# A change to a kernel

A Trainium2 kernel in raw Bass. Each change is traced through the code before it is run; then its result is given, and at the end why.

## The inputs

From the reference program:

~~~python
D_MODEL = 1024
BATCH = 1
SEQ = 1024
DEPTH = 1
DEC_BATCH = 8
DEC_SEQ = 1
PAST_LEN = 8192
PAGE_SIZE = 128
GDN_HEAD_DIM = 128
GDN_WIDTH = D_MODEL // 2
GDN_HEADS = GDN_WIDTH // GDN_HEAD_DIM
GDN_CHUNK = 64
CONV_WIDTH = 4
S5_CH_PER_GROUP = 16
S5_WIDTH = D_MODEL - GDN_WIDTH
S5_GROUPS = S5_WIDTH // S5_CH_PER_GROUP
S5_STATE = 64
MIX_WIDTH = GDN_WIDTH + S5_WIDTH
QKV_WIDTH = 3 * GDN_WIDTH
IN_COLS = QKV_WIDTH + GDN_WIDTH + 2 * GDN_HEADS + S5_WIDTH
N_EXPERTS = 16
N_EXPERT_GROUPS = 4
EXPERTS_PER_GROUP = N_EXPERTS // N_EXPERT_GROUPS
TOP_K = 2
D_EXPERT = 256
NORM_EPS = 1e-6
kernel_name = 'hymba_gdn_s5_grouped_moe_step'
~~~

The reference program's inputs, by name, type and shape:

~~~text
x_prompt: float32 [1, 1024, 1024]
x_sample: float32 [8, 1, 1024]
c_prompt: float32 [1, 1024]
c_sample: float32 [8, 1024]
state_conv: float32 [1, 8, 3, 1536]
state_gdn: float32 [1, 8, 4, 128, 128]
state_s5_re: float32 [1, 8, 32, 64]
state_s5_im: float32 [1, 8, 32, 64]
norm1_g: float32 [1, 1024]
norm2_g: float32 [1, 1024]
w_ada: float32 [1, 1024, 6144]
b_ada: float32 [1, 6144]
w_in: float32 [1, 1024, 2568]
conv_w: float32 [1, 4, 1536]
a_log: float32 [1, 4]
dt_bias: float32 [1, 4]
gdn_norm_g: float32 [1, 128]
s5_lambda_re: float32 [1, 32, 64]
s5_lambda_im: float32 [1, 32, 64]
s5_log_dt: float32 [1, 32]
s5_b_re: float32 [1, 32, 64, 16]
s5_b_im: float32 [1, 32, 64, 16]
s5_c_re: float32 [1, 32, 16, 64]
s5_c_im: float32 [1, 32, 16, 64]
s5_d: float32 [1, 512]
s5_glu_w: float32 [1, 512, 512]
s5_glu_b: float32 [1, 512]
s5_norm_g: float32 [1, 512]
w_out: float32 [1, 1024, 1024]
w_router: float32 [1024, 16]
b_router: float32 [16]
w_gate: float32 [1, 16, 1024, 256]
w_up: float32 [1, 16, 1024, 256]
w_down: float32 [1, 16, 256, 1024]
final_g: float32 [1024]
~~~

## The kernel

This version passes the check below. Parts that the changes do not touch are left out, as marked.

~~~python
from contextlib import ExitStack
import concourse.bass as bass
from concourse import mybir
ALU = mybir.AluOpType
ACT = mybir.ActivationFunctionType
AX = mybir.AxisListType
F32 = mybir.dt.float32
I32 = mybir.dt.int32
U32 = mybir.dt.uint32
P = 128
D = 1024
KD = D // P
SEQ = 1024
NT = SEQ // P
DEC = 8
T = SEQ + DEC
HEADS = 4
GW = 512
QKV = 3 * GW
MQ = QKV // P
CW = 4
GROUPS = 32
CH = 16
# ... lines 24 to 28 left out
EPS = 1e-6
SEG = T // 3
PI2 = 6.283185307179586
class Steps:
    def __init__(self, sem, at):
        self.sem, self.at, self.n = sem, at, 0
    def did(self, ins, name=None):
        ins.then_inc(self.sem, 1)
        self.n += 1
        if name is not None:
            self.at[name] = self.n
    def wait(self, eng, name):
        eng.wait_ge(self.sem, self.at.get(name, 1))
    def drain(self, eng):
        if self.n:
            eng.wait_ge(self.sem, self.n)
def emit(nc, A, O, marks):
    ctx = ExitStack()
    def sem(name):
        return ctx.enter_context(nc.semaphore(name))
    def steps(name):
        return Steps(sem(name), marks.setdefault(name, {}))
    def dram(name, shape, dt=F32):
        return nc.dram_tensor(name, shape, dt, kind="Internal").ap()
    with ctx:
        sb = lambda name, shape, dt=F32: ctx.enter_context(nc.sbuf_tensor(name, shape, dt))
        ps = [ctx.enter_context(nc.psum_tensor(f"bank{i}", [P, 512], F32)) for i in range(8)]
        ident = sb("ident", [P, P])
        vecT = sb("vecT", [P, 117])
        modT = sb("modT", [P, 48, 9])
        hT = sb("hT", [P, KD, T])
        tail = sb("tail", [P, MQ, 3 + DEC])
        small = sb("small", [P, 64])
        cT = sb("cT", [P, KD, 9])
        B_ADA, N1G, N2G, CONVW, GNG, SNG = 0, 48, 56, 64, 112, 113
        def bc(ap, shape, axis=2):
            return ap.unsqueeze(axis).to_broadcast(shape)
        def room(flat):
            at = [0]
            def part(rows, *shape):
                size = 1
                for n in shape:
                    size *= n
                v = flat[0:rows, at[0]:at[0] + size]
                at[0] += size
                assert at[0] <= flat.shape[1]
                if len(shape) == 2:
                    v = v.rearrange("p (a b) -> p a b", b=shape[1])
                elif len(shape) == 3:
# ... lines 78 to 238 stand in the diff
        Vd = msb("Vd", [DEC, GW])
        NG = 8
        small_room = msb("small_room", [P, 3648])
        s5_room = room(small_room[:, :])
        D16 = s5_room(CH, GROUPS)
        Bb, B2 = s5_room(P, GROUPS, CH), s5_room(P, GROUPS, CH)
        Q1, Q2 = s5_room(P, 4, P), s5_room(P, 4, P)
        X0 = s5_room(P, GROUPS, DEC)
        J = s5_room(P, P)
        LC = s5_room(P, 2, GROUPS, LAGS + 1)
        LB = s5_room(P, 2, GROUPS, LAGS)
        rho, ph = s5_room(P, GROUPS), s5_room(P, 2, GROUPS)
        s5 = {n: A["s5_" + n][0] for n in ("lambda_re", "lambda_im", "log_dt", "b_re", "b_im", "c_re", "c_im", "d")}
# ... lines 252 to 260 stand in the diff
        big_up = msb("big_up", [P, P])
        bd = msb("bd", [P, 4, P])
        pick = msb("pick", [P, 8, 8])
        s2 = ctx.enter_context(ExitStack())
        w_ring = s2.enter_context(nc.sbuf_tensor("w_ring", [P, 2, KD, 512], F32))
        w_gates = s2.enter_context(nc.sbuf_tensor("w_gates", [P, KD, 8], F32))
        pre = s2.enter_context(nc.sbuf_tensor("pre", [P, 2, 3 + T], F32))
        convd = s2.enter_context(nc.sbuf_tensor("convd", [P, MQ, 3, DEC], F32))
        crows = s2.enter_context(nc.sbuf_tensor("crows", [3 * DEC, QKV], F32))
# ... lines 270 to 275 left out
        crow1, crow2 = scratch(P, 4, P), scratch(P, 4, P)
        x0row = scratch(P, 2, P)
        w4 = scratch(P, 12, GROUPS)
        gate_rows = scratch(8, T)
        s5_land, s5_x0, s5_c = sem("s5_land"), sem("s5_x0"), sem("s5_c")
        w_in_v = A["w_in"][0].rearrange("(k p) n -> p k n", p=P)
# ... lines 282 to 299 stand in the diff
                sp.dma_start(dtl[:, :], s5["log_dt"].unsqueeze(0).to_broadcast([P, GROUPS])).then_inc(s5_land, 16)
                sp.dma_start(drow[:, :], s5["d"].rearrange("(g c) -> g c", c=CH)).then_inc(s5_land, 16)
                b_re, b_im = (s5[n].rearrange("g p c -> p g c") for n in ("b_re", "b_im"))
                for dst, src in ((B1[0:ST], b_re), (B1[ST:P], b_im), (B2[0:ST], b_im), (B2[ST:P], b_re)):
                    sp.dma_start(dst, src).then_inc(s5_land, 16)
                c_re, c_im = (s5[n].rearrange("(q g) c p -> (g c) q p", q=4) for n in ("c_re", "c_im"))
                for dst, src in ((crow1[:, :, 0:ST], c_re), (crow1[:, :, ST:P], c_im), (crow2[:, :, 0:ST], c_im), (crow2[:, :, ST:P], c_re)):
                    sp.dma_start(dst, src).then_inc(s5_c, 16)
                for n, name in enumerate(("state_s5_re", "state_s5_im")):
                    sp.dma_start(x0row[:, :, n * ST:(n + 1) * ST], A[name][0].rearrange("(x b) g p -> (b g) x p", x=2)).then_inc(s5_x0, 16)
                dve.wait(sp, "newrows")
                sp.dma_start(O["conv_p"][0, 0], newrows[0:3, :]).then_inc(conv_out, 16)
                sp.dma_start(O["conv_s"][0, :, 2, :], newrows[3:11, :]).then_inc(conv_out, 16)
                sp.dma_start(O["conv_s"][0, :, 0:2, :], A["state_conv"][0, :, 1:3, :]).then_inc(conv_out, 16)
# ... lines 314 to 338 stand in the diff
                t.wait_ge(gate_land, 16)
                act.wait(t, f"pre{MQ - 2}")
                for x in range(3):
                    for k in range(KD):
                        mm = t.matmul(ps[x][0:8, 0:SEG], w_gates[:, k, :], hT[:, k, x * SEG:(x + 1) * SEG], start=(k == 0), stop=(k == KD - 1))
                pe.did(mm, "gate_rows")
                act.wait(t, f"pre{MQ - 1}")
                dve.wait(t, "conv_state")
# ... lines 347 to 355 left out
                for step in range(2):
                    q = 3 + step
                    t.wait_ge(w_land[q % 2], 16 * (q // 2 + 1))
                    for i in range(9):
# ... lines 360 to 373 left out
                        if b == 1:
                            dve.wait(t, "crow")
# ... lines 376 to 384 left out
                dve.wait(t, "gates")
                act.wait(t, "Q")
                for m in range(MQ):
                    dst = ps[4 + m // 4]
                    mm = t.transpose(dst[0:11, (m % 4) * P:(m % 4 + 1) * P], tail[:, m, :], ident[:, :])
# ... lines 390 to 397 stand in the diff
                        dve.wait(a, f"conv{m - 2}")
                    else:
                        pool.wait(a, "pad")
                    for s in range(3):
                        act.did(a.activation(pre[:, m % 2, 3 + s * SEG:3 + (s + 1) * SEG],
                                             ps[3 * (m % 2) + s][:, 0:SEG], ACT.Copy), f"pre{m}")
                    if m >= 1:
                        dve.wait(a, f"conv{m - 1}")
                        act.did(a.activation(qkvT[:, m - 1, :], qkvT[:, m - 1, :], ACT.Silu))
                dve.wait(a, f"conv{MQ - 1}")
# ... lines 408 to 410 left out
                for b in range(18):
# ... lines 412 to 418 left out
                    elif b == 3:
# ... lines 420 to 423 left out
                        act.did(a.activation(X0[:, :, :].rearrange("p g (x b) -> p x b g", x=2),
                                             ps[4][:, 0:256].rearrange("p (x b g) -> p x b g", x=2, b=4), ACT.Copy), "X0")
                    i, n = b % 9, P if b % 9 < NT else DEC
                    pe.wait(a, f"zu{b}")
                    if b < 9:
                        act.did(a.activation(Z[0:n, i, :], ps[b % 4][0:n, :], ACT.Silu), f"zu{b}")
                    elif i < NT:
                        act.did(a.activation(V[:, :, i, :], ps[b % 4][:, :].rearrange("p (g c) -> p g c", c=CH), ACT.Copy), f"zu{b}")
                    else:
# ... lines 433 to 441 stand in the diff
                pool.drain(g)
                pool.did(g.affine_select(out=J[:, :], in_=J[:, :], compare_op=ALU.not_equal, fill=-1.0, base=-ST,
                                         pattern=[[-1, P]], channel_multiplier=1))
                pool.drain(g)
                pool.did(g.affine_select(out=J[:, :], in_=J[:, :], compare_op=ALU.not_equal, fill=1.0, base=ST,
                                         pattern=[[-1, P]], channel_multiplier=1), "clear")
                pool.did(g.memset(pick[:, :, :], 0.0))
                pool.drain(g)
                pool.did(g.affine_select(out=pick[:, :, :], in_=pick[:, :, :], compare_op=ALU.not_equal, fill=1.0,
                                         base=0, pattern=[[1, 8], [-1, 8]], channel_multiplier=0))
# ... lines 452 to 456 left out
                pool.did(g.affine_select(out=upper[:, :], in_=upper[:, :], compare_op=ALU.is_ge, fill=0.0,
                                         base=0, pattern=[[1, P]], channel_multiplier=-1))
                pool.did(g.affine_select(out=neg_lo[:, :], in_=neg_lo[:, :], compare_op=ALU.is_ge, fill=-BIG,
                                         base=0, pattern=[[1, P]], channel_multiplier=-1))
                pool.did(g.affine_select(out=big_up[:, :], in_=big_up[:, :], compare_op=ALU.is_ge, fill=0.0,
                                         base=0, pattern=[[1, P]], channel_multiplier=-1))
                for j, b in enumerate((16, 32, 64)):
                    blocks = bd[:, j, :].rearrange("p (n b) -> p n b", b=b)
                    pool.drain(g)
                    pool.did(g.affine_select(out=blocks, in_=blocks, compare_op=ALU.is_ge, fill=0.0,
                                             base=0, pattern=[[-b, P // b], [0, b]], channel_multiplier=1))
                    pool.drain(g)
                    pool.did(g.affine_select(out=blocks, in_=blocks, compare_op=ALU.is_ge, fill=0.0,
                                             base=b - 1, pattern=[[b, P // b], [0, b]], channel_multiplier=-1))
                for j in (3, 2, 1):
                    pool.drain(g)
# ... lines 473 to 478 stand in the diff
                dve.drain(v)
                for m in range(MQ):
                    act.wait(v, f"pre{m}")
                    w = [vecT[:, CONVW + i * MQ + m:CONVW + i * MQ + m + 1] for i in range(CW)]
                    y, yd = qkvT[:, m, 0:SEQ], qkvT[:, m, SEQ:T]
                    dve.did(v.tensor_copy(tail[:, m, :], pre[:, m % 2, SEQ:3 + T]))
                    dve.did(v.tensor_scalar(yd, convd[:, m, 0, :], w[0], None, ALU.mult))
                    dve.did(v.tensor_scalar(y, pre[:, m % 2, 0:SEQ], w[0], None, ALU.mult))
# ... lines 487 to 506 left out
                dve.did(v.tensor_scalar(crow2[:, :, :], crow2[:, :, :], -1.0, None, ALU.mult), "crow")
# ... lines 508 to 569 left out
                pool.wait(v, "pad")
# ... lines 571 to 595 left out
        Y, vb, kTn, at, qg, kd = (hT[:, :, :].rearrange("p k t -> p (k t)")[:, n * 1024:(n + 1) * 1024]
# ... lines 597 to 599 left out
        S = t3("S", [P, HEADS, P])
        zland = sem("zland")
# ... lines 602 to 604 left out
        hp_land, s_out = sem("hp_land"), sem("gdn_out")
        pe, act, dve, pool = steps("s3_pe"), steps("s3_act"), steps("s3_dve"), steps("s3_pool")
        def chunk(m, c):
            return qkvT[:, m, c * P:(c + 1) * P]
        with nc.Block() as block:
            @block.sync
            def _(sp):
                sp.dma_start(hp[:, 0, :], A["dt_bias"][0:1, :].to_broadcast([P, HEADS])).then_inc(hp_land, 16)
                sp.dma_start(hp[:, 1, :], A["a_log"][0:1, :].to_broadcast([P, HEADS])).then_inc(hp_land, 16)
                pool.wait(sp, "zeros")
                for n in range(SLOTS // 2 + 2):
                    sp.dma_start(xs_d[n * 2 * P:(n + 1) * 2 * P, :].rearrange("(a p) d -> p a d", p=P),
                                 Og[:, 4:8, :].rearrange("p i n -> p (i n)").rearrange("p (a d) -> p a d", a=2)).then_inc(zland, 16)
                dve.wait(sp, "S7_1")
                sp.dma_start(O["gdn_p"][0, 0].rearrange("h k v -> k h v"), S[:, :, :]).then_inc(s_out, 16)
                sp.wait_ge(s_out, 16)
            @block.gpsimd
            def _(g):
# ... lines 623 to 626 left out
                for c in range(NT):
                    b = c % 2
                    for l in range(2):
# ... lines 630 to 636 left out
                        act.wait(g, f"D{c}_{l}")
# ... lines 638 to 641 left out
                    for k in range(1, 4):
                        for l in range(2):
                            if k > 1:
                                pe.wait(g, f"Z{k - 1}_{c}_{l}")
# ... lines 646 to 649 left out
            def _(t):
                for m in range(2 * HEADS):
                    (dve if m % 2 else act).wait(t, f"sq{m}")
# ... lines 653 to 664 left out
                def scan_step(c, l, step):
                    b = c % 2
                    bank = ps[6 + l]
                    for hh in range(2):
                        h = 2 * l + hh
                        lo, hi = bank[:, hh * P:(hh + 1) * P], bank[:, 256 + hh * P:256 + (hh + 1) * P]
# ... lines 671 to 691 left out
                for c in range(NT):
# ... lines 693 to 760 left out
                    for k in range(1, 4):
# ... lines 762 to 768 left out
                        for l in range(2):
                            act.wait(t, f"Z{k}_{c}_{l}")
                            if k == 1:
                                act.wait(t, f"X{c}_{l}")
# ... lines 773 to 784 left out
            def _(a):
# ... lines 786 to 810 left out
                def flat(x):
                    return x.rearrange("p h n -> p (h n)")
                for c in range(NT):
# ... lines 814 to 838 left out
                    for l in range(2):
                        pe.wait(a, f"X{c}_{l}")
                        act.did(a.activation(flat(Xi[:, l]), ps[3 * l + 1][:, 0:256], ACT.Copy), f"X{c}_{l}")
                    for k in range(1, 4):
                        for l in range(2):
                            pe.wait(a, f"Z{k}_{c}_{l}")
# ... lines 845 to 847 left out
            def _(v):
# ... lines 849 to 860 left out
                pe.wait(v, f"ss{2 * HEADS - 1}")
# ... lines 862 to 876 left out
                def scan_r(c):
                    if c >= 0:
                        for l in range(2):
                            pe.wait(v, f"ks{c}_{l}")
# ... lines 881 to 896 left out
                for c in range(NT):
# ... lines 898 to 911 left out
                    for l in range(2):
                        pe.wait(v, f"kk{c}_{l}")
                        act.wait(v, f"D{c}_{l}")
# ... lines 915 to 943 left out
        s_in_land = sem("gdn_state_in")
# ... lines 945 to 957 left out
        with nc.Block() as block:
            @block.sync
            def _(sp):
                for b in range(DEC):
                    sp.dma_start(Sd[:, b], A["state_gdn"][0, b].rearrange("h k v -> k h v")).then_inc(s_in_land, 16)
                for b in range(DEC):
                    dve.wait(sp, f"S{b}")
                    sp.dma_start(O["gdn_s"][0, b].rearrange("h k v -> k h v"), Sd[:, b]).then_inc(s_out, 16)
                sp.wait_ge(s_out, 16 * (1 + DEC))
            @block.gpsimd
            def _(g):
                pool.did(g.memset(d8, 1.0))
                pool.did(g.memset(ones8, 1.0))
                pool.drain(g)
                pool.did(g.affine_select(out=d8, in_=d8, compare_op=ALU.is_equal, fill=0.0, base=0,
                                         pattern=[[1, DEC], [-1, DEC]], channel_multiplier=0))
                pool.drain(g)
                for h in range(HEADS):
                    for col, m in ((kcol, HEADS + h), (qcol, h)):
                        pool.did(g.tensor_tensor(col[:, h], bc(qkvT[:, m, SEQ:T], [P, DEC, DEC]), d8, ALU.mult), "cols")
            @block.scalar
            def _(a):
                act.did(a.activation(ad, gg[0:DEC, NT, :], ACT.Exp), "ad")
                dve.wait(a, "ssq")
                act.did(a.activation(sp_t[:, 0, 0:NT], sp_t[:, 0, 0:NT], ACT.Sqrt), "rms")
                for i in range(9):
                    n = P if i < NT else DEC
                    if i == NT:
                        dve.wait(a, "ssq8")
                        act.did(a.activation(sp_t[0:DEC, 0, NT], sp_t[0:DEC, 0, NT], ACT.Sqrt), "rms8")
                    pe.wait(a, f"oT{i}")
                    act.did(a.activation(hT[:, 0:HEADS, i * P:i * P + n], ps[i % 4][:, :].rearrange("p (h n) -> p h n", h=HEADS)[:, :, 0:n],
                                         ACT.Copy, scale=vecT[:, GNG:GNG + 1]), f"oT{i}")
# ... lines 991 to 1032 left out
            def _(v):
# ... lines 1034 to 1037 left out
                def squares(tiles, n, name):
                    x = Og[0:n, tiles, :].rearrange("p i (h n) -> p i h n", h=HEADS)
                    y = sqv.rearrange("p i (h n) -> p i h n", h=HEADS) if n == P else sqd[0:n].unsqueeze(1)
                    ms = sp_t[0:n, 0, tiles, :]
# ... lines 1042 to 1061 left out
                pe.wait(v, "rows")
# ... lines 1063 to 1078 left out
                for b in range(DEC):
# ... lines 1080 to 1083 left out
                    if b == 0:
                        act.wait(v, "rms")
# ... lines 1086 to 1124 left out
        ada_col_land = [sem("ada_col_land0"), sem("ada_col_land1")]
        ada_row = z2[0:9, :, :].rearrange("p g n -> p (g n)")
        def load_ada(sp, c):
            sp.dma_start(ada_col[c % 2][:, :, :], w_ada[:, :, (4 + c) * 512:(5 + c) * 512]).then_inc(ada_col_land[c % 2], 16)
# ... lines 1129 to 1131 left out
        tt_land, s5_out = sem("tt_land"), sem("s5_out")
        pe, act, dve, pool = steps("s4_pe"), steps("s4_act"), steps("s4_dve"), steps("s4_pool")
        with nc.Block() as block:
# ... lines 1135 to 1156 left out
            def _(g):
# ... lines 1158 to 1180 left out
                for q in range(4):
                    gs, Es = slice(q * NG, (q + 1) * NG), Es2[:, q % 2]
                    for bnk in range(2):
                        dve.wait(g, f"rot{q}_{bnk}")
                        part = slice(4 * bnk, 4 * bnk + 4)
# ... lines 1186 to 1194 left out
            def _(t):
                pool.wait(t, "clear")
                for q in range(4):
# ... lines 1198 to 1233 left out
                    lo, hi = q * NG, (q + 1) * NG
# ... lines 1235 to 1276 left out
            def _(a):
                for q in range(4):
# ... lines 1279 to 1281 left out
                    for bnk in range(2):
                        src = ps[bnk][:, :].rearrange("p (g n) -> p g n", g=4)
                        part = slice(4 * bnk, 4 * bnk + 4)
# ... lines 1285 to 1312 left out
            def _(v):
# ... lines 1314 to 1319 left out
                def tables(q):
                    gs = slice(q * NG, (q + 1) * NG)
                    CL, CS, Ec, Es = CL2[:, q % 2], CS2[:, q % 2], Ec2[:, q % 2], Es2[:, q % 2]
                    def table(dst, tmp, lam, x, y, n, op, name, first=0):
                        shape = [P, NG, n, CH]
# ... lines 1325 to 1354 left out
                for q in range(4):
# ... lines 1356 to 1367 left out
                    for bnk in range(2):
                        part = slice(4 * bnk, 4 * bnk + 4)
                        src, turned = (ps[x + bnk][:, :].rearrange("p (g n) -> p g n", g=4) for x in (0, 2))
# ... lines 1371 to 1407 left out
            def _(sp):
                sp.dma_start(glu_w[:, :, :], A["s5_glu_w"][0].rearrange("(k p) n -> p k n", p=P)).then_inc(g_land, 16)
                sp.dma_start(glu_b[:, :], A["s5_glu_b"][0:1, :].to_broadcast([P, GW])).then_inc(g_land, 16)
                sp.dma_start(w_out[:, :, :], A["w_out"][0].rearrange("(k p) n -> p k n", p=P)).then_inc(land6, 16)
                sp.dma_start(X2[:, 0:NT, :], A["x_prompt"][0].rearrange("(i p) d -> p i d", p=P)).then_inc(land6, 16)
                sp.dma_start(X2[0:DEC, NT, :], A["x_sample"].rearrange("b o d -> (b o) d")).then_inc(land6, 16)
                sp.dma_start(w_r[:, :, :], A["w_router"].rearrange("(k p) e -> p k e", p=P)).then_inc(rland, 16)
                sp.dma_start(b_r[:, :], A["b_router"].unsqueeze(0).to_broadcast([P, EXPERTS])).then_inc(rland, 16)
# ... lines 1416 to 1474 left out
                dve.did(v.tensor_scalar(small[:, 10:19], small[:, 0:9], 1.0 / GW, EPS, ALU.mult, ALU.add), "ms")
# ... lines 1476 to 1525 left out
            def _(sp):
                pe.wait(sp, "mix8_1")
                for e in range(2):
                    load_gate_up(sp, e, e)
                    load_down(sp, e, e)
# ... lines 1531 to 1779 left out
        t7 = lambda name, shape: s7.enter_context(nc.sbuf_tensor(name, shape, F32))
        xin = [t7(f"xin{p}", [P, D]) for p in range(2)]
        xT = [t7(f"xT{p}", [P, KD, P]) for p in range(2)]
# ... lines 1783 to 1792 left out
        def pairs(eng, body, tail=None):
# ... lines 1794 to 1802 left out
            def _(sp):
                with sp.Fori(1, EXPERTS // 2) as it:
                    for b in range(2):
                        done = sp.value_load(exp_t[0:1, bass.ds(it * 2 + (b - 1), 1)], min_val=1, max_val=SLOTS)
                        sp.wait_ge(gu_ps, done)
                        load_gate_up(sp, it * 2 + b, b)
                        sp.wait_ge(dn_ps, done)
                        load_down(sp, it * 2 + b, b)
            @block.gpsimd
            def _(g):
                def load(s, p):
                    g.dma_start(xin[p][:, :], xs_v[bass.ds(s, 1)].rearrange("o p d -> p (o d)")).then_inc(x_in[p], 16)
                def body(it):
                    if isinstance(it, int):
                        load(1, 1)
                    else:
                        g.wait_ge(xT_ps, it * 2)
                        load(it * 2 + 1, 1)
                    g.wait_ge(xT_ps, it * 2 + 1)
                    load(it * 2 + 2, 0)
                load(0, 0)
                pairs(g, body)
# ... lines 1825 to 1944 left out
            def _(sp):
                sp.dma_start(fg[:, :], A["final_g"].unsqueeze(0).to_broadcast([P, D])).then_inc(fland, 16)
                for i in range(9):
                    dve.wait(sp, f"yn{i}")
                    if i < NT:
                        sp.dma_start(O["y_p"][0, i * P:(i + 1) * P, :], yn[:, i % 2, :]).then_inc(y_fin[i % 2], 16)
                    else:
                        sp.dma_start(O["y_s"][:, 0, :], yn[0:DEC, i % 2, :]).then_inc(y_fin[i % 2], 16)
                sp.wait_ge(y_fin[0], 16 * 5)
                sp.wait_ge(y_fin[1], 16 * 4)
            @block.gpsimd
            def _(g):
                for i in range(9):
                    n = P if i < NT else DEC
                    if i >= 3:
                        dve.wait(g, f"c{i - 3}")
                        act.wait(g, f"c0_{i - 3}")
                    for j in range(2):
                        g.indirect_dma_start(ya[0:n, i % 3, j, :], None, ys_d, bass.IndirectOffsetOnAxis(ap=pos[0:n, i, j:j + 1], axis=0)).then_inc(ygot[i % 3], 16)
            @block.tensor
            def _(t):
                for half_ in range(2):
                    for k in range(4):
                        mm = t.matmul(ps[half_][:, k * P:(k + 1) * P], modT[:, GT2 + 4 * half_ + k, 0:1].to_broadcast([P, P]), ident[:, :], start=True, stop=True)
                        mm = t.matmul(ps[2 + half_][0:DEC, k * P:(k + 1) * P], modT[:, GT2 + 4 * half_ + k, 1:9], ident[:, :], start=True, stop=True)
                pe.did(mm, "gt2")
# ... lines 1971 to 1977 left out
                def scaled(i):
                    n = P if i < NT else DEC
                    a.wait_ge(ygot[i % 3], 32 * (i // 3 + 1))
                    if i >= 2:
                        dve.wait(a, f"x{i - 2}")
                    act.did(a.activation(sq8[0:n, i % 2, :], ya[0:n, i % 3, 0, :], ACT.Copy, scale=combine[0:n, i, 0:1]), f"c0_{i}")
# ... lines 1984 to 2042 left out
    for _ in range(2):
        nc = new_core()
        A = {n: nc.dram_tensor("in_" + n, shape, F32, kind="ExternalInput").ap() for n, shape in shapes}
# ... lines 2046 to 2057 left out
~~~

## The check

Each version is built for the chip and then run in the instruction-level simulator with its race detector on. The run must end, and the outputs must be finite and agree with the reference within bounds. A version can fail by a data race, a semaphore race, a deadlock, NaN or inf, wrong values, a read of memory that it has not written, or a refusal by the build. The simulator fills memory that was never written with NaN and refuses most reads of bytes that still belong to an earlier tile. The race detector takes semaphore waits and drains, with what follows from them, as order. Queue order serves between TensorE's matmuls and transposes, except in the row-tile case below; on another engine it does not order a compute instruction's write after an earlier compute instruction's read, whatever the distance. It also counts as data races, when nothing orders them, two engines on one PSUM bank and 32-partition quadrant, reads included; two matmuls from different row tiles of one tiling mode into one bank and quadrant; and two Pool instructions in which different Q7 cores both read or both write the same 16 partitions, the cores being counted from each operand's start partition. A wait on an engine's compute instruction covers its earlier compute instructions. Most reads of SBUF or PSUM bytes last written under another tensor's name are refused, padding included.

## Change 1, to the kernel above

~~~diff
--- before.py
+++ after.py
@@ -78,161 +78,6 @@
                     v = v.rearrange("p (a b c) -> p a b c", b=shape[1], c=shape[2])
                 return v
             return part
-        front = ctx.enter_context(ExitStack())
-        fsb = lambda name, shape, dt=F32: front.enter_context(nc.sbuf_tensor(name, shape, dt))
-        loads1, x_land = sem("loads1"), sem("x_land")
-        ada_land = [sem(f"ada_land{q}") for q in range(4)]
-        pe, act, dve, pool = steps("s1_pe"), steps("s1_act"), steps("s1_dve"), steps("s1_pool")
-        ada_in = fsb("ada_in", [P, 4, KD, 512])
-        X = fsb("X", [P, 9, D])
-        crow = fsb("crow", [9, D])
-        vrow = fsb("vrow", [117, P])
-        sq = fsb("sq", [P, D])
-        A1 = fsb("A1", [P, KD, 9])
-        ada_row = fsb("ada_row", [9, 4, 512])
-        w_ada = A["w_ada"][0].rearrange("(k p) n -> p k n", p=P)
-        rows = [(A["b_ada"][0], 48), (A["norm1_g"][0], 8), (A["norm2_g"][0], 8),
-                (A["conv_w"][0].rearrange("i n -> (i n)"), 48), (A["gdn_norm_g"][0], 1),
-                (A["s5_norm_g"][0], 4)]
-        def load_rows(eng, some, at):
-            for v, n in some:
-                eng.dma_start(vrow[at:at + n, :], v.rearrange("(m p) -> m p", p=P)).then_inc(loads1, 16)
-                at += n
-        with nc.Block() as block:
-            @block.sync
-            def _(sp):
-                sp.dma_start(crow[0:1, :], A["c_prompt"]).then_inc(loads1, 16)
-                sp.dma_start(crow[1:9, :], A["c_sample"]).then_inc(loads1, 16)
-                load_rows(sp, rows[0:2], 0)
-            @block.gpsimd
-            def _(g):
-                pool.did(g.memset(ident[:, :], 0.0))
-                pool.drain(g)
-                pool.did(g.affine_select(out=ident[:, :], in_=ident[:, :], compare_op=ALU.not_equal, fill=1.0,
-                                         base=0, pattern=[[-1, P]], channel_multiplier=1), "ident")
-            @block.scalar
-            def _(a):
-                load_rows(a, rows[2:6], B_ADA + N2G)
-                for q in (0, 2):
-                    a.dma_start(ada_in[:, q], w_ada[:, :, q * 512:(q + 1) * 512]).then_inc(ada_land[q], 16)
-                a.dma_start(X[:, 0:NT, :], A["x_prompt"][0].rearrange("(i p) d -> p i d", p=P)).then_inc(x_land, 16)
-                a.dma_start(X[0:DEC, NT, :], A["x_sample"].rearrange("b o d -> (b o) d")).then_inc(x_land, 16)
-                for q in (1, 3):
-                    a.dma_start(ada_in[:, q], w_ada[:, :, q * 512:(q + 1) * 512]).then_inc(ada_land[q], 16)
-                a.wait_ge(loads1, 16 * 8)
-                act.did(a.activation(crow[:, :], crow[:, :], ACT.Silu), "silu_c")
-                a.wait_ge(x_land, 32)
-                dve.wait(a, "clear_ss")
-                for i in range(9):
-                    n = P if i < NT else DEC
-                    act.drain(a)
-                    act.did(a.activation(sq[0:n, :], X[0:n, i, :], ACT.Square, accum_out=small[0:n, i:i + 1]), "ss")
-                dve.wait(a, "ms")
-                act.did(a.activation(small[:, 10:19], small[:, 10:19], ACT.Sqrt), "rms")
-                dve.wait(a, "A1_0")
-                for i in range(NT):
-                    pe.wait(a, f"xT0_{i}")
-                    for k in range(4):
-                        act.did(a.activation(hT[:, k, i * P:(i + 1) * P], ps[i % 3][:, k * P:(k + 1) * P],
-                                             ACT.Identity, scale=A1[:, k, 0:1], bias=modT[:, k, 0:1]), f"hT0_{i}")
-                dve.wait(a, "A1_1")
-                for i in range(0, NT, 2):
-                    pe.wait(a, f"xT1_{i}")
-                    for k in range(4, KD):
-                        act.did(a.activation(hT[:, k, i * P:(i + 1) * P], ps[i % 3 + 3][:, (k - 4) * P:(k - 3) * P],
-                                             ACT.Identity, scale=A1[:, k, 0:1], bias=modT[:, k, 0:1]), f"hT1_{i}")
-            @block.tensor
-            def _(t):
-                pool.wait(t, "ident")
-                t.wait_ge(loads1, 16 * 8)
-                act.wait(t, "silu_c")
-                for k in range(KD):
-                    mm = t.transpose(ps[7][:, k * 9:k * 9 + 9], crow[:, k * P:(k + 1) * P], ident[0:9, 0:9])
-                mm = t.transpose(ps[7][:, 128:128 + 117], vrow[:, :], ident[0:117, 0:117])
-                pe.did(mm, "vec")
-                dve.wait(t, "cT")
-                def ada(q):
-                    t.wait_ge(ada_land[q], 16)
-                    for k in range(KD):
-                        mm = t.matmul(ps[(6, 5, 7, 4)[q]][0:9, :], cT[:, k, :], ada_in[:, q, k, :], start=(k == 0), stop=(k == KD - 1))
-                    pe.did(mm, f"ada{q}")
-                def ada_transposes(half_):
-                    dve.wait(t, f"ada_row{2 + half_}")
-                    for n in range(2):
-                        for m in range(4):
-                            mm = t.transpose(ps[6 + half_][:, 36 * n + 9 * m:36 * n + 9 * m + 9], ada_row[:, half_ + 2 * n, m * P:(m + 1) * P], ident[0:9, 0:9])
-                    pe.did(mm, f"adaT{half_}")
-                def x_transpose(half_, i):
-                    n, b = P if i < NT else DEC, i % 3 + 3 * half_
-                    dve.wait(t, f"xs{i}")
-                    if i >= 3:
-                        (dve if half_ and (i - 3) % 2 else act).wait(t, f"hT{half_}_{i - 3}")
-                    for k in range(4):
-                        mm = t.transpose(ps[b][:, k * P:k * P + n], X[0:n, i, (4 * half_ + k) * P:(4 * half_ + k + 1) * P], ident[0:n, 0:n])
-                    pe.did(mm, f"xT{half_}_{i}")
-                dve.wait(t, "vecT")
-                ada(0)
-                ada(2)
-                ada_transposes(0)
-                ada(1)
-                for i in range(9):
-                    x_transpose(0, i)
-                ada(3)
-                ada_transposes(1)
-                for i in range(9):
-                    x_transpose(1, i)
-            @block.vector
-            def _(v):
-                dve.did(v.memset(small[:, :], 1.0), "clear_ss")
-                pe.wait(v, "vec")
-                dve.did(v.tensor_copy(cT[:, :, :].rearrange("p k n -> p (k n)"), ps[7][:, 0:72]), "cT")
-                dve.did(v.tensor_copy(vecT[:, :], ps[7][:, 128:128 + 117]), "vecT")
-                def rows_copy(q):
-                    pe.wait(v, f"ada{q}")
-                    dve.did(v.tensor_copy(ada_row[:, q, :], ps[(6, 5, 7, 4)[q]][0:9, :]), f"ada_row{q}")
-                def modulation(half_):
-                    pe.wait(v, f"adaT{half_}")
-                    for n in range(2):
-                        m0 = 8 * n + 4 * half_
-                        dve.did(v.tensor_tensor(modT[:, m0:m0 + 4, :], ps[6 + half_][:, 36 * n:36 * n + 36].rearrange("p (m n) -> p m n", m=4),
-                                                bc(vecT[:, B_ADA + m0:B_ADA + m0 + 4], [P, 4, 9]), ALU.add))
-                    dve.drain(v)
-                    ks = slice(4 * half_, 4 * half_ + 4)
-                    dve.did(v.tensor_scalar(A1[:, ks, :], modT[:, 8 + 4 * half_:12 + 4 * half_, :], 1.0, None, ALU.add))
-                    dve.drain(v)
-                    dve.did(v.tensor_tensor(A1[:, ks, :], A1[:, ks, :], bc(vecT[:, N1G + 4 * half_:N1G + 4 * half_ + 4], [P, 4, 9]), ALU.mult), f"A1_{half_}")
-                    dve.drain(v)
-                rows_copy(0)
-                rows_copy(2)
-                modulation(0)
-                act.wait(v, "ss")
-                dve.did(v.tensor_scalar(small[:, 10:19], small[:, 0:9], 1.0 / D, EPS, ALU.mult, ALU.add), "ms")
-                act.wait(v, "rms")
-                dve.did(v.reciprocal(small[:, 20:29], small[:, 10:19]))
-                dve.drain(v)
-                for i in range(9):
-                    n = P if i < NT else DEC
-                    dve.did(v.tensor_scalar(X[0:n, i, :], X[0:n, i, :], small[0:n, 20 + i:21 + i], None, ALU.mult), f"xs{i}")
-                for half_ in range(2):
-                    ks = slice(4 * half_, 4 * half_ + 4)
-                    if half_ == 1:
-                        rows_copy(1)
-                        rows_copy(3)
-                        modulation(1)
-                    for i in range(9):
-                        if i < NT and (half_ == 0 or i % 2 == 0):
-                            continue
-                        pe.wait(v, f"xT{half_}_{i}")
-                        if i < NT:
-                            for k in range(4, KD):
-                                dve.did(v.tensor_scalar(hT[:, k, i * P:(i + 1) * P], ps[i % 3 + 3][:, (k - 4) * P:(k - 3) * P],
-                                                        A1[:, k, 0:1], modT[:, k, 0:1], ALU.mult, ALU.add), f"hT1_{i}")
-                        else:
-                            src = ps[i % 3 + 3 * half_][:, :].rearrange("p (k n) -> p k n", k=4)[:, :, 0:DEC]
-                            dve.did(v.tensor_tensor(hT[:, ks, SEQ:T], src, A1[:, ks, 1:9], ALU.mult))
-                            dve.drain(v)
-                            dve.did(v.tensor_tensor(hT[:, ks, SEQ:T], hT[:, ks, SEQ:T], modT[:, ks, 1:9], ALU.add))
-        front.close()
         mid = ctx.enter_context(ExitStack())
         msb = lambda name, shape, dt=F32: mid.enter_context(nc.sbuf_tensor(name, shape, dt))
         V = msb("V", [P, GROUPS, LAGS, CH])
@@ -252,9 +97,10 @@
         ROUND = 12582912.0
         mid2 = ctx.enter_context(ExitStack())
         msb = lambda name, shape, dt=F32: mid2.enter_context(nc.sbuf_tensor(name, shape, dt))
-        Z = msb("Z", [P, 9, GW])
+        ZO = msb("ZO", [P, 18, GW])
+        Z, Og = ZO[:, 0:9, :], ZO[:, 9:18, :]
+        X = ZO[:, :, :].rearrange("p i n -> p (i n)").rearrange("p (i d) -> p i d", d=D)
         gates = msb("gates", [P, 9, 8])
-        Og = msb("Og", [P, 9, GW])
         qkvT = msb("qkvT", [P, MQ, T])
         upper = msb("upper", [P, P])
         neg_lo = msb("neg_lo", [P, P])
@@ -282,18 +128,52 @@
         BIG = 1e30
         w_cols = [0, 512, 1024, QKV, QKV + GW + 8]
         w_land, w_first = [sem("w_in_a"), sem("w_in_b")], sem("w_first")
+        cland, vland = sem("c_land"), sem("vec_land")
+        x_land = [sem(f"x_land{n}") for n in range(4)]
+        ada_land = [[sem(f"ada_land{h}_{n}") for n in range(4)] for h in range(2)]
+        XG = ((0, 1), (2, 3), (4, 5), (6, 7, 8))
+        early = room(w_ring[:, 1].rearrange("p k n -> p (k n)"))
+        crow, sq, vrow = early(9, D), early(P, D), early(117, P)
+        ada_row, cP = early(P, 2, 512), early(P, KD, 32)
+        A1 = Q1.rearrange("p q n -> p (q n)")[:, 0:72].rearrange("p (k n) -> p k n", k=KD)
+        pickq = Q2.rearrange("p q n -> p (q n)")[:, 0:18].rearrange("p (n b) -> p n b", n=2)
+        qflat = qkvT[:, :, :].rearrange("p m t -> p (m t)")
+        vflat = V[:, :, :, :].rearrange("p g j c -> p (g j c)")
+        w_ada = A["w_ada"][0].rearrange("(k p) n -> p k n", p=P)
+        def ada_in(h, k):
+            flat, at = (qflat, k) if h == 0 else (vflat, k) if k < 4 else (qflat, k + 4)
+            return flat[:, at * D:(at + 1) * D].rearrange("p (n c) -> p n c", n=2)
+        rows = [(A["b_ada"][0], 48), (A["norm1_g"][0], 8), (A["norm2_g"][0], 8),
+                (A["conv_w"][0].rearrange("i n -> (i n)"), 48), (A["gdn_norm_g"][0], 1),
+                (A["s5_norm_g"][0], 4)]
         gate_land, conv_land, conv_out = sem("gate_land"), sem("conv_land"), sem("conv_out")
         pe, act, dve, pool = steps("s2_pe"), steps("s2_act"), steps("s2_dve"), steps("s2_pool")
         with nc.Block() as block:
             @block.sync
             def _(sp):
+                def load_ada(h):
+                    for k in range(KD):
+                        src = w_ada[:, k, 0:2 * D].rearrange("p (n h c) -> p h n c", n=2, h=2)[:, h]
+                        sp.dma_start(ada_in(h, k), src).then_inc(ada_land[h][k // 2], 16)
+                sp.dma_start(crow[0:1, :], A["c_prompt"]).then_inc(cland, 16)
+                sp.dma_start(crow[1:9, :], A["c_sample"]).then_inc(cland, 16)
+                for n, tiles in enumerate(XG):
+                    for i in tiles:
+                        if i < NT:
+                            sp.dma_start(X[:, i, :], A["x_prompt"][0, i * P:(i + 1) * P, :]).then_inc(x_land[n], 16)
+                        else:
+                            sp.dma_start(X[0:DEC, NT, :], A["x_sample"].rearrange("b o d -> (b o) d")).then_inc(x_land[n], 16)
+                load_ada(0)
+                sp.dma_start(w_ring[:, 0, :, 0:256], w_in_v[:, :, 0:256]).then_inc(w_first, 16)
+                load_ada(1)
+                sp.dma_start(crows[:, :], A["state_conv"][0].rearrange("b i n -> (b i) n")).then_inc(conv_land, 16)
+                sp.dma_start(w_ring[:, 0, :, 256:512], w_in_v[:, :, 256:512]).then_inc(w_land[0], 16)
                 with nc.allow_non_contiguous_dma(reason="eight gate columns"):
                     sp.dma_start(w_gates[:, :, :], w_in_v[:, :, QKV + GW:QKV + GW + 8]).then_inc(gate_land, 16)
-                sp.dma_start(crows[:, :], A["state_conv"][0].rearrange("b i n -> (b i) n")).then_inc(conv_land, 16)
                 for q in range(1, 5):
-                    if q >= 2:
-                        pe.wait(sp, f"chunk{q - 2}")
+                    pe.wait(sp, f"chunk{q - 2}" if q >= 2 else "adaT1")
                     sp.dma_start(w_ring[:, q % 2], w_in_v[:, :, w_cols[q]:w_cols[q] + 512]).then_inc(w_land[q % 2], 16)
+                dve.wait(sp, "hT1")
                 for n, name in enumerate(("lambda_re", "lambda_im")):
                     for rep in range(2):
                         sp.dma_start(lamrow[:, n, rep * ST:(rep + 1) * ST], s5[name]).then_inc(s5_land, 16)
@@ -314,25 +194,90 @@
                 sp.wait_ge(conv_out, 48)
             @block.tensor
             def _(t):
+                pool.wait(t, "ident")
+                t.wait_ge(cland, 32)
+                act.wait(t, "silu_c")
+                for k in range(KD):
+                    mm = t.transpose(ps[7][:, k * 9:k * 9 + 9], crow[:, k * P:(k + 1) * P], ident[0:9, 0:9])
+                t.wait_ge(vland, 16 * 6)
+                mm = t.transpose(ps[7][:, 128:128 + 117], vrow[:, :], ident[0:117, 0:117])
+                pe.did(mm, "vec")
+                for i in range(9):
+                    n = P if i < NT else DEC
+                    dve.wait(t, f"xs{i}")
+                    for half_ in range(2):
+                        b = 3 * half_ + i % 3
+                        if i >= 3:
+                            (dve if half_ else act).wait(t, f"ev{half_}_{i - 3}")
+                        for k in range(4):
+                            mm = t.transpose(ps[b][:, k * P:k * P + n], X[0:n, i, (4 * half_ + k) * P:(4 * half_ + k + 1) * P], ident[0:n, 0:n])
+                        pe.did(mm, f"xT{half_}_{i}")
+                def ada(h):
+                    if h == 0:
+                        pool.wait(t, "cT0")
+                        dve.wait(t, "cT")
+                    else:
+                        dve.wait(t, "ada_row0")
+                    for k in range(KD):
+                        if k % 2 == 0:
+                            t.wait_ge(ada_land[h][k // 2], 32)
+                        for n in range(2):
+                            j = 32 * (2 * n + k % 2)
+                            mm = t.matmul(ps[6][j:j + 32, :], cP[:, k, :], ada_in(h, k)[:, n, :], start=(k < 2), stop=(k >= KD - 2))
+                    pe.did(mm, f"ada{h}")
+                def ada_turn(h):
+                    if h == 0:
+                        dve.wait(t, "vecT")
+                        pool.wait(t, "pickq")
+                    else:
+                        dve.wait(t, "A1_0")
+                    dve.wait(t, f"ada_row{h}")
+                    for m in range(4):
+                        mm = t.matmul(ps[7][:, 384 + 18 * m:402 + 18 * m], ada_row[:, h, m * P:(m + 1) * P], pickq.rearrange("p n b -> p (n b)"), start=True, stop=True)
+                    pe.did(mm, f"adaT{h}")
                 def conv_state():
                     t.wait_ge(conv_land, 16)
                     for x in range(MQ):
                         mm = t.transpose(ps[7][:, x * 24:x * 24 + 24], crows[:, x * P:(x + 1) * P], ident[0:24, 0:24])
                     pe.did(mm, "conv_state")
-                for m in range(MQ):
+                def qkv(m, s, ks):
                     q = m // 4
-                    if m % 4 == 0:
-                        t.wait_ge(w_first if q == 0 else w_land[q % 2], 16 * (q // 2 + 1))
-                    if m == 1:
-                        conv_state()
+                    for k in ks:
+                        mm = t.matmul(ps[3 * (m % 2) + s][:, 0:SEG], w_ring[:, q % 2, k, (m % 4) * P:(m % 4 + 1) * P],
+                                      hT[:, k, s * SEG:(s + 1) * SEG], start=(k == 0), stop=(k == KD - 1))
+                    return mm
+                def modulated(h):
+                    dve.wait(t, f"hT{h}")
+                    act.wait(t, f"hT{h}")
+                lo, hi = range(4), range(4, KD)
+                ada(0)
+                ada_turn(0)
+                t.wait_ge(w_first, 16)
+                for half_ in range(2):
+                    (dve if half_ else act).wait(t, f"ev{half_}_8")
+                modulated(0)
+                for s in range(3):
+                    qkv(0, s, lo)
+                qkv(1, 0, lo)
+                ada(1)
+                qkv(1, 1, lo)
+                ada_turn(1)
+                qkv(1, 2, lo)
+                conv_state()
+                modulated(1)
+                for m in range(2):
+                    for s in range(3):
+                        mm = qkv(m, s, hi)
+                    pe.did(mm, f"qkv{m}")
+                for m in range(2, MQ):
+                    q = m // 4
                     if m == 2:
                         t.wait_ge(w_land[0], 16)
-                    if m >= 2:
-                        act.wait(t, f"pre{m - 2}")
+                    elif m % 4 == 0:
+                        t.wait_ge(w_land[q % 2], 16 * (q // 2 + 1))
+                    act.wait(t, f"pre{m - 2}")
                     for s in range(3):
-                        for k in range(KD):
-                            mm = t.matmul(ps[3 * (m % 2) + s][:, 0:SEG], w_ring[:, q % 2, k, (m % 4) * P:(m % 4 + 1) * P],
-                                          hT[:, k, s * SEG:(s + 1) * SEG], start=(k == 0), stop=(k == KD - 1))
+                        mm = qkv(m, s, range(KD))
                     pe.did(mm, f"qkv{m}")
                     if m % 4 == 3:
                         pe.at[f"chunk{q}"] = pe.n
@@ -390,8 +335,41 @@
                 pe.did(mm, "newrows")
             @block.scalar
             def _(a):
-                for x, landed in enumerate((w_first, w_land[0])):
-                    a.dma_start(w_ring[:, 0, :, x * 256:(x + 1) * 256], w_in_v[:, :, x * 256:(x + 1) * 256]).then_inc(landed, 16)
+                at = 0
+                for v, n in rows:
+                    a.dma_start(vrow[at:at + n, :], v.rearrange("(m p) -> m p", p=P)).then_inc(vland, 16)
+                    at += n
+                a.wait_ge(cland, 32)
+                act.did(a.activation(crow[:, :], crow[:, :], ACT.Silu), "silu_c")
+                dve.wait(a, "clear_ss")
+                def squares(i):
+                    n = P if i < NT else DEC
+                    a.wait_ge(x_land[min(i // 2, 3)], 32 if i < 6 else 48)
+                    act.drain(a)
+                    act.did(a.activation(sq[0:n, :], X[0:n, i, :], ACT.Square, accum_out=small[0:n, i:i + 1]), f"ss{i}")
+                def root(part, name):
+                    dve.wait(a, "ms" + name)
+                    act.did(a.activation(small[:, part], small[:, part], ACT.Sqrt), "rms" + name)
+                def evict(i):
+                    n = P if i < NT else DEC
+                    pe.wait(a, f"xT0_{i}")
+                    act.did(a.activation(hT[:, 0:4, i * P:i * P + n], ps[i % 3][:, :].rearrange("p (k n) -> p k n", k=4)[:, :, 0:n], ACT.Copy), f"ev0_{i}")
+                for i in range(4):
+                    squares(i)
+                root(slice(10, 14), "0")
+                for i in range(4, 9):
+                    squares(i)
+                    if i < 8:
+                        evict(i - 4)
+                root(slice(14, 19), "1")
+                for i in range(4, 9):
+                    evict(i)
+                for h in range(2):
+                    dve.wait(a, f"A1_{h}")
+                    if h == 0:
+                        dve.wait(a, "ev1_8")
+                    for k in (4 * h + 1, 4 * h + 3):
+                        act.did(a.activation(hT[:, k, 0:SEQ], hT[:, k, 0:SEQ], ACT.Identity, scale=A1[:, k, 0:1], bias=modT[:, k, 0:1]), f"hT{h}")
                 for m in range(MQ):
                     pe.wait(a, f"qkv{m}")
                     if m >= 2:
@@ -433,9 +411,18 @@
                         act.did(a.activation(Vd[:, :], ps[b % 4][0:n, :], ACT.Copy), f"zu{b}")
             @block.gpsimd
             def _(g):
-                pool.did(g.memset(Z[:, NT, :], 0.0))
+                pool.did(g.memset(ident[:, :], 0.0))
+                pool.did(g.memset(cP, 0.0), "cT0")
+                pool.drain(g)
+                pool.did(g.affine_select(out=ident[:, :], in_=ident[:, :], compare_op=ALU.not_equal, fill=1.0,
+                                         base=0, pattern=[[-1, P]], channel_multiplier=1), "ident")
+                pool.drain(g)
+                for n in range(2):
+                    pool.did(g.tensor_tensor(pickq[:, n], ident[:, 64 * n:64 * n + 9], ident[:, 64 * n + 32:64 * n + 41], ALU.add), "pickq")
                 pool.did(g.memset(gates[:, NT, :], 0.0))
-                pool.did(g.memset(pre[:, :, 0:3], 0.0), "pad")
+                pool.did(g.memset(pre[:, :, 0:3], 0.0))
+                pe.wait(g, "xT1_8")
+                pool.did(g.memset(Z[:, NT, :], 0.0), "pad")
                 pool.did(g.memset(J[:, :], 0.0))
                 pool.did(g.memset(LC[:, 0, :, 0:1], 1.0))
                 pool.did(g.memset(LC[:, 1, :, 0:1], 0.0))
@@ -473,6 +460,60 @@
                     pool.did(g.tensor_tensor(bd[:, j, :], bd[:, j, :], bd[:, j - 1, :], ALU.subtract))
             @block.vector
             def _(v):
+                dve.did(v.memset(small[:, :], 1.0), "clear_ss")
+                pe.wait(v, "vec")
+                pool.wait(v, "cT0")
+                turned = ps[7][:, 0:72].rearrange("p (k n) -> p k n", k=KD)
+                dve.did(v.tensor_copy(cP[:, :, 0:9], turned), "cT")
+                dve.did(v.tensor_copy(cT[:, :, :], turned))
+                dve.did(v.tensor_copy(vecT[:, :], ps[7][:, 128:128 + 117]), "vecT")
+                def inverse_rms(lo, hi, name):
+                    act.wait(v, f"ss{hi - 1}")
+                    dve.did(v.tensor_scalar(small[:, 10 + lo:10 + hi], small[:, lo:hi], 1.0 / D, EPS, ALU.mult, ALU.add), "ms" + name)
+                    act.wait(v, "rms" + name)
+                    dve.did(v.reciprocal(small[:, 20 + lo:20 + hi], small[:, 10 + lo:10 + hi]))
+                    dve.drain(v)
+                def scaled(i):
+                    n = P if i < NT else DEC
+                    dve.did(v.tensor_scalar(X[0:n, i, :], X[0:n, i, :], small[0:n, 20 + i:21 + i], None, ALU.mult), f"xs{i}")
+                def evict(i):
+                    n = P if i < NT else DEC
+                    pe.wait(v, f"xT1_{i}")
+                    dve.did(v.tensor_copy(hT[:, 4:KD, i * P:i * P + n], ps[3 + i % 3][:, :].rearrange("p (k n) -> p k n", k=4)[:, :, 0:n]), f"ev1_{i}")
+                inverse_rms(0, 4, "0")
+                for i in range(4):
+                    scaled(i)
+                for i in range(4):
+                    evict(i)
+                inverse_rms(4, 9, "1")
+                scaled(4)
+                scaled(5)
+                for i in range(4, 9):
+                    if i + 2 < 9:
+                        scaled(i + 2)
+                    evict(i)
+                def modulation(h):
+                    pe.wait(v, f"ada{h}")
+                    dve.did(v.tensor_copy(ada_row[:, h, :], ps[6][:, :]), f"ada_row{h}")
+                    pe.wait(v, f"adaT{h}")
+                    turned = ps[7][:, 384:456].rearrange("p (m n b) -> p n m b", m=4, n=2)
+                    ks = slice(4 * h, 4 * h + 4)
+                    for n in range(2):
+                        m0 = 8 * n + 4 * h
+                        dve.did(v.tensor_tensor(modT[:, m0:m0 + 4, :], turned[:, n], bc(vecT[:, B_ADA + m0:B_ADA + m0 + 4], [P, 4, 9]), ALU.add))
+                    dve.drain(v)
+                    dve.did(v.scalar_tensor_tensor(out=A1[:, ks, :], in0=modT[:, 8 + 4 * h:12 + 4 * h, :], scalar=1.0,
+                                                   in1=bc(vecT[:, N1G + 4 * h:N1G + 4 * h + 4], [P, 4, 9]), op0=ALU.add, op1=ALU.mult), f"A1_{h}")
+                    dve.drain(v)
+                    if h == 0:
+                        act.wait(v, "ev0_8")
+                    for k in (4 * h, 4 * h + 2):
+                        dve.did(v.tensor_scalar(hT[:, k, 0:SEQ], hT[:, k, 0:SEQ], A1[:, k, 0:1], modT[:, k, 0:1], ALU.mult, ALU.add))
+                    dve.did(v.tensor_tensor(hT[:, ks, SEQ:T], hT[:, ks, SEQ:T], A1[:, ks, 1:9], ALU.mult))
+                    dve.drain(v)
+                    dve.did(v.tensor_tensor(hT[:, ks, SEQ:T], hT[:, ks, SEQ:T], modT[:, ks, 1:9], ALU.add), f"hT{h}")
+                modulation(0)
+                modulation(1)
                 pe.wait(v, "conv_state")
                 dve.did(v.tensor_copy(convd[:, :, :, :].rearrange("p m i b -> p m b i"),
                                       ps[7][:, 0:24 * MQ].rearrange("p (m b i) -> p m b i", m=MQ, i=3)), "conv_state")
~~~

### Trace

1. The diff, in order.
   - The `front` block goes: its SBUF tensors, `loads1`, the s1 steps, and the end-of-block barrier.
   - `Z`, `Og` and `X` become views of `ZO` [P,18,512].
   - New semaphores: `cland`, `vland`, `x_land[4]`, `ada_land[2][4]`. The `early` room lies in `w_ring[:,1]`; `A1` and `pickq` lie in Q1 and Q2; `ada_in` lies in qkvT and V.
   - SP: new load order; chunk 1 waits for `adaT1`, and the s5 loads wait for `hT1`.
   - PE: transposes of c, vec and x; column-tiled `ada` in bank 6; `ada_turn` and `conv_state` in bank 7; split qkv groups in banks 0 to 5.
   - ACT: vec loads, squares, roots, evictions, half of the modulation.
   - Pool: ident, cP, pickq; the Z pad moves behind `xT1_8`.
   - DVE: statistics, scaling, evictions, modulation.

2. Space and views. `early` takes 1024+1024+128+1024+256 = 3456 of 4096 elements. qflat has 12*1032 = 12384; the last `ada_in` slot, at=11, ends at 12288. The four h=1 slots in V end at 4096, the size of V if LAGS is 8, as the `i < NT` writes into V suggest. X needs 9*1024 = 9216 = 18*512. Z and Og together had the same size, so `ZO` adds nothing and the removed tensors only free space.

3. Is any overlay overwritten too early? The chunk 1 load into `w_ring[:,1]` waits for `adaT1`. By then PE has read crow, vrow, cP and ada_row, and `sq` is finished, since `xs8` needs `ss8`. qkvT is first written by the conv on DVE after `pre0`, hence after `qkv0`, which follows `ada(1)` on PE. `Z[:,8]` is flat 4096 to 4607, inside X tile 4; the Pool memset waits for `xT1_8`. These accesses are ordered.

4. Semaphore counts. `cland` reaches 32 from two loads. `vland` reaches 96 from six loads covering 48+8+8+48+1+4 = 117 rows. `x_land[0..2]` reach 32, and the last reaches 48 with tiles 6, 7 and 8. Each `ada_land` reaches 32 from a pair of k. `w_land[0]` is 16 after the second half of chunk 0 and 32 after chunk 2, which cannot be issued before `chunk0`; PE waits for 16 at m=2 and 32 at m=8. All are full counts.

5. Can the engines deadlock? ACT does squares 0..3, then root 0; DVE scales 0..3; PE transposes 0 and fills `xT*_0`. At i=3 PE waits for `ev0_0`, which ACT gives after `squares(4)`, and `ev1_0`, which DVE gives before its second `inverse_rms`. ACT then reaches `squares(8)`, DVE gives `ms1`, and tiles 4 to 8 follow. SP stops at `adaT1` only after both ada halves, chunk 0 and crows are issued. No cycle appears.

6. Bank 6. In `ada`, k=0 writes partitions 0:32 and 64:96, and k=1 writes 32:64 and 96:128, each with start. k=2..7 accumulate over the same quadrants. All operands start at partition 0, so there is one row tile and four column tiles. The Trainium skill (PSUM page) makes start act per bank and quadrant, so each chain keeps its sum. `ada(1)` waits for `ada_row0`. cP columns 9..31 are zero from `cT0`, so ps[6] is fully written; pickq adds rows b and b+32 for n=0, and b+64 and b+96 for n=1, which is the correct fold.

7. Banks 0 to 5. PE reuses bank `3*half_+i%3` after `ev*_{i-3}`, and the qkv groups begin after `ev0_8` and `ev1_8`. Groups m=0 and m=1 stay open over their `lo` and `hi` parts, but each of the six lies in a bank of its own, and the interleaved `ada(1)` and turns use 6 and 7. No start clears an open group.

8. Bank 7, first uses. `vec` is written, then read by DVE up to `vecT`; `ada_turn(0)` waits for `vecT`. `ada_turn(1)` writes ps[7][:,384:456] after `A1_0`, which follows the DVE reads of the first turn. These are ordered.

9. Bank 7, last uses. After `ada_turn(1)` PE runs `qkv(1, 2, lo)`, `conv_state()`, and only then `modulated(1)`. `conv_state` waits for `conv_land` alone and transposes into `ps[7][:, x * 24:x * 24 + 24]`, columns 0:288 on all partitions. Meanwhile DVE in `modulation(1)` passes `pe.wait(v, "adaT1")` and reads `turned[:, n]`, columns 384:456 of bank 7, twice. Does anything place those reads before the transposes? `conv_land` comes from the crows DMA, which SP issues with no wait on DVE. `qkv(1, 2, lo)` contains no wait. The last DVE waits on PE's path are `A1_0` and `ada_row1`, both earlier than the reads. `hT1` would cover them but stands after `conv_state`.

10. In the other direction DVE waits for `adaT1`, not `conv_state`, before reading. The bytes are disjoint, but the PSUM page states that a TensorE write and a VectorE read on one bank and quadrant collide at different columns too. The accesses are therefore unordered in both directions.

11. A second place on ACT. The modulation of k=1 and 3 reads `hT[:, k, 0:SEQ]` and overwrites it after waits for `A1_0` and `ev1_8`. Tiles 6 and 7 were written by ACT's own `evict`. `A1_0` precedes DVE's `act.wait(v, "ev0_8")`, and PE has waited only up to `ev0_5` for tile 8. There is no `act.drain`. ACT's read after its own write of columns 768:1024 thus has no completion order either. The k=5 and 7 reads are covered by `A1_1`.

12. Weighing: space, counts, deadlock and accumulation close. Step 9 leaves a bank 7 conflict without an ordering edge on any schedule, and step 11 adds a same-engine hazard that may be met earlier. Both fall in the same class, so the forecast is a data race reported by the detector.

Verdict before the run: it fails with a data race (chance of passing: 6 in 100).

### Result

The version failed with a data race.

~~~text
RaceCondition: Single-core race (core 0)
READ(hT) without proper synchronization with prior op WRITE(hT) which is Activation instruction #25, but this READ is only synchronized with Activation instructions through #24.
Prior Instruction I-882 : ACT Activation wait:S[s2_pe]>=14 out=[dt.float32@hT_set+768:[[8256, 128], [1032, 4], [1, 128]]] in=[dt.float32@bank0_set:[[512, 128], [1, 512]], 0, 1, 0] func=ActivationFunctionType.Copy  update:S[s2_act]++1
Current Instruction I-889 : ACT Activation wait:S[s2_dve]>=26 out=[dt.float32@hT_set+1032:[[8256, 128], [1, 1024]]] in=[dt.float32@hT_set+1032:[[8256, 128], [1, 1024]], dt.float32@modT_set+9:[[432, 128], [1, 1]], dt.float32@small_room_set+1065:[[3648, 128], [1, 1]], 0] func=ActivationFunctionType.Identity  update:S[s2_act]++1
~~~

## Trying a fix

Step 11 found this. Activation #25, I-882, is `evict(6)`: offset 768 is its column start. I-889, at offset 1032, is the k=1 modulation; PE's `ev0_5` wait covers only #24. ACT must drain its evictions first. Step 9's bank 7 conflict needs an `A1_1` wait.

~~~diff
--- before.py
+++ after.py
@@ -264,4 +264,5 @@
                 ada_turn(1)
                 qkv(1, 2, lo)
+                dve.wait(t, "A1_1")
                 conv_state()
                 modulated(1)
@@ -368,4 +369,5 @@
                     dve.wait(a, f"A1_{h}")
                     if h == 0:
+                        act.drain(a)
                         dve.wait(a, "ev1_8")
                     for k in (4 * h + 1, 4 * h + 3):
~~~

The drain waits for all 21 counted ACT steps, through `ev0_8`, before hT is read. `A1_1` follows both DVE reads of `turned` and needs only `ada1` and `adaT1`, which PE has already issued, so no cycle forms. No count or space total changes. The remaining risk is a later overlay fault in left-out lines, such as what `scratch` shares, which the first message hid. Chance of passing: 83 in 100.

The patched version passed the check.

The pass confirms the ordering for `hT`. The `A1_1` wait closes step 9's gap by the code, but no run tested that hunk alone, and the patched version was not run on a chip. Both edits cure. Given up is the overlap of `conv_state()` with DVE's second modulation up to `A1_1`. The forecast says `A1_1` "needs only `ada1` and `adaT1`"; DVE also passes `act.wait(v, "ev0_8")`, which PE has passed too. Its `scratch` risk was a guess at left-out lines.

## Why change 1 failed

The deciding rule comes from the task: the detector takes waits and drains as order, and queue order on ACT is not completion order. Before the change ACT modulated while evicting, from PSUM straight into `hT`, so it never read `hT` back in that block. For bank 7 the task's rule is that two engines on one bank and quadrant need an order even at different bytes; earlier, `conv_state()` stood in a later block than the modulation.

On a chip the outcome for `hT` is unclear. The Trainium skill (VectorE page) reports stale same-engine reads, on ScalarE for an accumulator output used as the next `scale`, but here `evict(7)`, `evict(8)` and a wait intervene.

The trace in hindsight. Step 11 decided the reported race and step 9 named the second fault from the code; the first run stopped at its first race, so no message shows that one. The patched version orders both places. By the Trainium skill's PSUM page the bank 7 overlap would be a collision on hardware even at different columns. Step 12 left open which fault is met first; the run met the `hT` read. Step 2 rested on a guess, "if LAGS is 8", a left-out value.

To carry over. When a reordering makes an engine read in place what it wrote itself, give it a drain or a wait on its own last write, or trace which of its own completions the other engines' waits really carry back, up to the last tile written. When PE writes a PSUM bank and 32-partition quadrant that another engine also accesses, check that a wait orders the two, even at different columns.
